# A change to a kernel

A Trainium2 kernel in raw Bass. Each change is traced through the code before it is run; then its result is given, and at the end why.

## The inputs

From the reference program:

~~~python
D_MODEL = 1024
BATCH = 1
SEQ = 512
DEPTH = 2
CTX_LEN = 256
GRID_W = 64
N_MIXERS = 2
N_CONV_LAYERS = (DEPTH + 1) // 2
N_RET_LAYERS = DEPTH // 2
CONV_WIDTH = 31
RET_HEADS = 4
RET_DK = D_MODEL // RET_HEADS
RET_DV = D_MODEL // RET_HEADS
RET_QK = RET_HEADS * RET_DK
RET_V = RET_HEADS * RET_DV
RET_IN = 2 * RET_QK + 3 * RET_V
RET_CHUNK = 128
FFN_DIM = ((8 * D_MODEL // 3 + 127) // 128) * 128
FFN_CONV_WIDTH = 3
ROPE_BASE = 10000.0
NORM_EPS = 1e-6
GN_EPS = 1e-5
kernel_name = "hybrid_conformer_retention_dit"
_drawn_inputs = setup_inputs
def setup_inputs(seed: int = 0) -> dict:
    key = jax.random.key(seed)
    ks = jax.random.split(key, 32)
    f32 = jnp.float32
    d, f = D_MODEL, FFN_DIM
    na, nb = N_CONV_LAYERS, N_RET_LAYERS
    def nrm(k, shape, scale):
        return jax.random.normal(k, shape, f32) * scale
    base_decay = jnp.asarray(np.log(-np.log(1.0 - 2.0 ** (-5.0 - np.arange(RET_HEADS)))), dtype=f32)
    return {
        "x": nrm(ks[0], (BATCH, SEQ, d), 1.0),
        "c": nrm(ks[1], (BATCH, d), 1.0),
        "ctx": nrm(ks[2], (BATCH, CTX_LEN, d), 1.0),
        "c_ctx": nrm(ks[3], (d,), 1.0),
        "ada_w": nrm(ks[4], (DEPTH, d, 6 * d), 0.5 * d ** -0.5),
        "ada_b": nrm(ks[5], (DEPTH, 6 * d), 0.01),
        "norm1_g": 1.0 + nrm(ks[6], (DEPTH, d), 0.02),
        "norm2_g": 1.0 + nrm(ks[7], (DEPTH, d), 0.02),
        "conv_pw1_w": nrm(ks[8], (na, d, 2 * d), d ** -0.5),
        "conv_pw1_b": nrm(ks[9], (na, 2 * d), 0.01),
        "conv_dw_w": nrm(ks[10], (na, CONV_WIDTH, d), CONV_WIDTH ** -0.5),
        "conv_dw_b": nrm(ks[11], (na, d), 0.01),
        "conv_ln_g": 1.0 + nrm(ks[12], (na, d), 0.02),
        "conv_ln_b": nrm(ks[13], (na, d), 0.01),
        "conv_pw2_w": nrm(ks[14], (na, d, d), d ** -0.5),
        "conv_pw2_b": nrm(ks[15], (na, d), 0.01),
        "ret_w_in": nrm(ks[16], (nb, d, RET_IN), d ** -0.5),
        "ret_w_out": nrm(ks[17], (nb, RET_V, d), RET_V ** -0.5),
        "ret_decay_f": base_decay[None, :] + nrm(ks[18], (nb, RET_HEADS), 0.01),
        "ret_decay_b": base_decay[None, :] + nrm(ks[19], (nb, RET_HEADS), 0.01),
        "ret_gn_f": 1.0 + nrm(ks[20], (nb, RET_V), 0.02),
        "ret_gn_b": 1.0 + nrm(ks[21], (nb, RET_V), 0.02),
        "ffn_w_in": nrm(ks[22], (DEPTH, d, 2 * f), d ** -0.5),
        "ffn_dw_w": nrm(ks[23], (DEPTH, FFN_CONV_WIDTH, f), FFN_CONV_WIDTH ** -0.5),
        "ffn_dw_b": nrm(ks[24], (DEPTH, f), 0.01),
        "ffn_w_out": nrm(ks[25], (DEPTH, f, d), f ** -0.5),
        "final_g": 1.0 + nrm(ks[26], (d,), 0.02),
    }
def setup_inputs(seed=0):
    import zlib
    import numpy as np
    out = dict(_drawn_inputs(seed))
    spreads = {}
    factors = {'ada_b': 2.978,
     'norm1_g': 5.068,
     'norm2_g': 6.264,
     'conv_pw1_b': 8.0,
     'conv_dw_b': 8.0,
     'conv_ln_g': 8.0,
     'conv_ln_b': 8.0,
     'conv_pw2_b': 8.0,
     'ret_gn_f': 8.0,
     'ret_gn_b': 8.0,
     'ffn_dw_b': 8.0,
     'final_g': 2.792}
    for name, (base, spread) in spreads.items():
        noise = np.random.default_rng([zlib.crc32(name.encode()), seed]).standard_normal(out[name].shape)
        drawn = base * np.exp(spread * noise) if base else spread * noise
        out[name] = __import__('jax').numpy.asarray(drawn.astype(out[name].dtype))
    for name, factor in factors.items():
        out[name] = (out[name] * factor).astype(out[name].dtype)
    return out
~~~

## The kernel

This version passes the check below. Parts that the changes do not touch are left out, as marked.

~~~python
from contextlib import ExitStack
import concourse.bass as bass
from concourse import mybir
F32 = mybir.dt.float32
F32R = mybir.dt.float32r
ALU = mybir.AluOpType
ACT = mybir.ActivationFunctionType
ds = bass.ds
P = 128
D = 1024
KT = D // P
LAT, CTX = 512, 256
# ... lines 13 to 29 left out
RING = 4
PW1, PW2 = 0, KT
FFN0 = PW2 + KT // 2
FFN_BLOCKS = FT + 4 * len(CHUNKS)
RET = FFN0 + FFN_BLOCKS
RET_OUT = RET + 5 * HEADS
# ... lines 36 to 38 left out
NORM_PARTS = [3, 3, 3, 3, 2, 2]
PARTS_BEFORE = [sum(NORM_PARTS[:n]) for n in range(7)]
# ... lines 41 to 84 left out
def backbone(nc, x, c, ctx_tok, c_ctx, ada_w, ada_b, norm1_g, norm2_g, pw1_w, pw1_b, dw_w, dw_b, ln_g, ln_b,
             pw2_w, pw2_b, ret_w_in, ret_w_out, decay_f, decay_b, gn_f, gn_b, ffn_w_in, ffn_dw_w, ffn_dw_b,
             ffn_w_out, final_g, eye, ages, tri_low, tri_up, rope_row, rope_col, token_cols, out):
    with ExitStack() as stack:
        def sb(name, shape, dt=F32, where=stack):
            return where.enter_context(nc.sbuf_tensor(name, shape, dt))
        def sem(name):
            return stack.enter_context(nc.semaphore(name))
# ... lines 93 to 115 left out
        tcol = sb("tcol", [P, 6])
# ... lines 117 to 133 left out
        with ExitStack() as ph:
# ... lines 135 to 141 left out
            decay = sb("decay", [P, 2, LAT], F32, ph)
            iota = sb("iota", [P, LAT], F32, ph)
# ... lines 144 to 155 left out
        norm_buf = [tmp[:, 0], tmp[:, 1], sq[:, 0], sq[:, 1]]
        q_dec = tmp[:, 0:2, :].rearrange("p a b -> p (a b)")[:, 0:2 * LAT].rearrange("p (a b) -> p a b", a=2)
        rot = tmp[:, 0:2, :].rearrange("p a b -> p (a b)")[:, 2 * LAT:3 * LAT]
        cosd = rstd[:, 0:LAT]
        gate = sq[:, 0:2, :].rearrange("p a b -> p (a b)")[:, 0:LT * DH].rearrange("p (a b) -> p a b", a=LT)
        gn_row = sq[:, 0:2, :].rearrange("p a b -> p (a b)")[:, LT * DH:LT * DH + 2 * DH].rearrange(
            "p (a b) -> p a b", a=2)
        kctx = scores[:, 0, 0:4 * DH].rearrange("p (d t v) -> p d t v", d=2, t=CT)
        vctx = scores[:, 1, 0:2 * DH].rearrange("p (t v) -> p t v", t=CT)
        xin = conv[:, :, :].rearrange("p a b -> p (a b)")[:, 0:6 * D].rearrange("p (t d) -> p t d", t=6)
        prow = tmp[:, :, :].rearrange("p a b -> p (a b)")[:, 0:768].rearrange("p (a b) -> p a b", b=P)
        otok = conv[:, :, :].rearrange("p a b -> p (a b)")[:, 0:LT * D].rearrange("p (t d) -> p t d", t=LT)
        ps = stack.enter_context(nc.psum_tensor("ps", [P, 8, 512], F32))
        raw_ready = [sem(f"raw_ready{r}") for r in range(RING)]
        hi_ready = sem("hi_ready")
        lo_ready = sem("lo_ready")
# ... lines 172 to 177 stand in the diff
        tokens_in = [sem("tokens_in0"), sem("tokens_in1"), sem("tokens_in2")]
        ada_first_in = [sem(f"ada_first_in{g}") for g in range(4)]
        part_done = sem("part_done")
        stat_sq = sem("stat_sq")
        stat_used = sem("stat_used")
        filled = sem("filled")
        par_T = sem("par_T")
        par_ready = sem("par_ready")
        silu_c_ready = sem("silu_c_ready")
        ada_in = [sem("ada_in0"), sem("ada_in1")]
        ada_done = sem("ada_done")
        ada_row_ready = sem("ada_row_ready")
        ada_T = sem("ada_T")
        mod_sum = sem("mod_sum")
        mod_ready = sem("mod_ready")
        xT_done = sem("xT_done")
# ... lines 194 to 207 left out
        h_lo_ready = sem("h_lo_ready")
# ... lines 209 to 224 left out
        age_ready = sem("age_ready")
# ... lines 226 to 246 left out
        def stat_bank(norm, t):
            bank = (1, 4, 5)[t] if norm < 2 else 6 + (PARTS_BEFORE[norm] + t) % 2
# ... lines 249 to 261 left out
        @block.sync
        def _(sp):
            for n, (lo, rows, src) in enumerate([
                    (0, 96, ada_b.rearrange("l (t p) -> (l t) p", p=P)),
                    (NORM1, 16, norm1_g.rearrange("l (t p) -> (l t) p", p=P)),
                    (NORM2, 16, norm2_g.rearrange("l (t p) -> (l t) p", p=P)),
                    (PW1_B, 16, pw1_b.rearrange("l (t p) -> (l t) p", p=P)),
                    (DW_B, 8, dw_b.rearrange("l (t p) -> (l t) p", p=P)),
                    (LN_G, 8, ln_g.rearrange("l (t p) -> (l t) p", p=P)),
                    (LN_B, 8, ln_b.rearrange("l (t p) -> (l t) p", p=P)),
                    (PW2_B, 8, pw2_b.rearrange("l (t p) -> (l t) p", p=P)),
                    (FFN_DW_B, 44, ffn_dw_b.rearrange("l (t p) -> (l t) p", p=P)),
                    (FINAL_G, 8, final_g.rearrange("(t p) -> t p", p=P)),
                    (C_COL, 8, c.rearrange("b (t p) -> (b t) p", p=P)),
                    (C_COL + 8, 8, c_ctx.rearrange("(t p) -> t p", p=P)),
                    (DW_W, 128, dw_w[0].rearrange("k (t p) -> (k t) p", p=P)[0:128]),
                    (DW_W + 128, 120, dw_w[0].rearrange("k (t p) -> (k t) p", p=P)[128:248]),
# ... lines 279 to 285 stand in the diff
                             (decay_log[:, 0:HEADS], decay_f.to_broadcast([P, HEADS])),
                             (decay_log[:, HEADS:], decay_b.to_broadcast([P, HEADS]))):
                sp.dma_start(dst, src).then_inc(consts_in, 16)
            def load(unit, r, src):
                if not (isinstance(unit, int) and unit < RING):
                    sp.wait_ge(lo_ready, unit - (RING - 1))
                k = src.shape[0] // P
                sp.dma_start(w_raw[:, r, 0:k * P].rearrange("p (k n) -> p k n", n=P),
                             src.rearrange("(k p) n -> p k n", p=P)).then_inc(raw_ready[r], 16)
            def load_pairs(first, w, half, n):
                def body(i):
                    for q in range(2):
                        for h in range(2):
                            load(2 * first + 4 * i + 2 * q + h, 2 * q + h,
                                 w[:, ds(i * (2 * P) + (q * P + h * half), P)])
                if first == PW1:
                    body(0)
                with sp.Fori(1 if first == PW1 else 0, n // 2) as i:
                    body(i)
            def load_cols(first, w, n):
                with sp.Fori(0, n // 2) as i:
# ... lines 307 to 316 left out
            sp.wait_ge(ada_done, 4)
# ... lines 318 to 320 left out
            for h in range(HEADS):
                for part in range(5):
                    for u in range(2):
                        unit = 2 * (RET + 5 * h + part) + u
# ... lines 325 to 327 left out
            for t in range(2):
                for jj in range(KT // 2):
                    n = 4 * t + jj
                    sp.wait_ge(slot_read[n % 2], (S_OUT + n) // 2 + 1)
                    cols = slice(2 * jj * P, 2 * (jj + 1) * P)
                    sp.dma_start(out[0].rearrange("(t p) d -> p t d", p=P)[:, 2 * t:2 * t + 2, cols],
                                 otok[:, 2 * t:2 * t + 2, cols]).then_inc(stored, 16)
            sp.wait_ge(stored, 16 * KT)
        @block.gpsimd
        def _(pool):
            nc.gpsimd.memset(mean_of[:], 1.0 / D).then_inc(filled, 1)
            nc.gpsimd.memset(eps[:, 0:1], NORM_EPS).then_inc(filled, 1)
            nc.gpsimd.memset(eps[:, 1:2], GN_EPS).then_inc(filled, 1)
            nc.gpsimd.memset(silu_c[:], 0.0).then_inc(filled, 1)
            def load_group(layer, col, done):
                for half in range(2):
                    pool.wait_ge(ada_done, done + half)
                    rows = slice(half * D // 2, (half + 1) * D // 2)
                    pool.dma_start(ada[:, half], ada_w[layer][rows, ds(col, GROUP * P)]
                                   .rearrange("(k p) n -> p k n", p=P)).then_inc(ada_in[half], 16)
            for m in range(4):
                for half in range(2):
# ... lines 350 to 356 stand in the diff
            with pool.Fori(0, KT) as i:
                load_group(0, i * (GROUP * P) + 4 * GROUP * P, 4 * i + 7)
                load_group(1, i * (GROUP * P), 4 * i + 9)
            with pool.Fori(0, 4) as i:
                load_group(1, i * (GROUP * P) + KT * GROUP * P, 2 * i + 39)
            for h in range(HEADS):
                if h == 0:
                    pool.wait_ge(h_lo_ready, KT * PARTS_BEFORE[4])
                    for dst, src in ((iota, ages), (tlow, tri_low), (tup, tri_up)):
                        pool.dma_start(dst[:], src).then_inc(ages_in, 16)
                else:
                    pool.wait_ge(y_step, 3 * h)
                for n, g in enumerate((gn_f, gn_b)):
                    pool.dma_start(gn_row[:, n, :], g[:, h * DH:(h + 1) * DH].to_broadcast([P, DH])) \
                        .then_inc(gn_in, 16)
        @block.tensor
        def _(pe):
# ... lines 374 to 381 left out
            def unit_product(unit, r, kt, src, streams, ready=None, done=unit_done, ks=None):
                s_hi, s_lo = src
# ... lines 384 to 396 left out
            def pair_block(blk, q, s, half, src, both, ready):
                slot_free(s, half)
                for h in range(2):
# ... lines 400 to 402 left out
                    unit_product(2 * blk + h, 2 * q + h, KT, src, streams, ready)
            def sum_squares(norm, t):
                g = PARTS_BEFORE[norm] + t
# ... lines 406 to 408 left out
            def sum_tiles(norm, t, n_at, steps, src):
                for n in range(steps):
                    pe.wait_ge(stat_sq, n_at + n + 1)
                    tiles = src(n)
# ... lines 413 to 416 left out
            def full_units(unit, s, n, kt, src, both, ready, middle=None):
                def streams(u):
                    return [(slot((s + u) % 2, 0), LATS)] + ([(slot((s + u) % 2, 2)[:, 0:CTX], CTXS)] if both else [])
                for u in range(2):
                    slot_free(s + u, None)
                    unit_product(unit + u, u, kt, src, streams(u), ready, None, range(kt - 2))
                if middle is not None:
                    middle()
                for u in range(2):
                    unit_product(unit + u, u, kt, src, streams(u), ready, unit_done, range(kt - 2, kt))
                for u in range(2, n):
                    slot_free(s + u, None)
                    unit_product(unit + u, u % RING, kt, src, streams(u))
            def out_phase(blk, s, kt, src, both, ready):
                full_units(2 * blk, s, KT, kt, src, both, ready)
# ... lines 432 to 436 left out
            def by_parts(unit, s, kt, src, parts, norm):
                for t in range(parts):
                    for i in range(4):
                        n = 4 * t + i
                        part_slot_free(s, n)
                        unit_product(unit + i, i, kt, src, [(slot((s + n) % 2, n // 2 % 3)[:, 0:PART], part(t))],
# ... lines 443 to 445 left out
            def out_phase_norm(blk, s, kt, src, both, ready, norm, middle=None):
                full_units(2 * blk, s, FULL, kt, src, both, ready, middle)
                by_parts(2 * blk + FULL, s + FULL, kt, src, 3 if both else 2, norm)
# ... lines 449 to 465 left out
                    pe.wait_ge(mod_sum, m)
                for t in range(GROUP):
                    o = nc.tensor.transpose(ps[:, 7, t * P:(t + 1) * P], ada_row(m)[:, t * P:(t + 1) * P], ident[:])
                o.then_inc(ada_T, 1)
            def token_transposes(t):
                pe.wait_ge(tokens_in[t], 32)
                for jj in range(KT // 2):
                    s = S_XT + 4 * t + jj
                    slot_free(s, None)
                    for a in range(2):
                        for tt in range(2):
                            m = nc.tensor.transpose(slot(s % 2, 0)[:, a * PART + tt * P:a * PART + (tt + 1) * P],
                                                    xin[:, 2 * t + tt, (2 * jj + a) * P:(2 * jj + a + 1) * P], ident[:])
                    m.then_inc(xT_done, 1)
            def token_squares(t):
                sum_tiles(0, t, 4 * t, 4, lambda n: [first_squares(t, n)[:, a, :] for a in range(2)])
# ... lines 482 to 488 stand in the diff
            m.then_inc(par_T, 1)
# ... lines 490 to 498 stand in the diff
                ada_transposes(m - 1)
            ada_transposes(3)
            def conv_taps(b, p):
                n = b + S_PW1 // 2
                pe.wait_ge(slot_read[1], n)
                pe.wait_ge(diag_ready, b + 1)
                pe.wait_ge(u_lo_ready, b + 1)
                for k in range(PE_TAPS):
                    for a, u in ((diag_hi, u_hi), (diag_hi, u_lo), (diag_lo, u_hi)):
                        first, last = k == 0 and a is diag_hi and u is u_hi, k == PE_TAPS - 1 and a is diag_lo
                        mm(slot(1, 0), a[:, p, k, :], u[:, k:k + LAT], first, last)
                        m = mm(slot(1, 2)[:, 0:CTX], a[:, p, k, :], u[:, CTX_OUT + k:OUTW + k], first, last)
                m.then_inc(conv_done, 1)
            def pw1_body(i):
                for q in range(2):
                    b = 2 * i + q
                    pe.wait_ge(slot_read[0], b + S_PW1 // 2)
                    if isinstance(i, int) and b == 0:
                        for t in range(3):
                            if t == 2:
                                ada_products(4)
                            for h in range(2):
                                o = slot(0, 2)[:, h * CTX:(h + 1) * CTX] if t == 2 else slot(0, h)[:, part(t)]
                                unit_product(h, h, KT, (H_hi, H_lo), [(o, part(t))], (h_lo_ready, KT * t),
# ... lines 523 to 553 left out
            src = (H_hi, H_lo)
            for t in range(3):
                for i in range(4):
                    n = 4 * t + i
                    part_slot_free(S_PW2, n)
                    unit_product(2 * PW2 + i, i, KT, src, [(slot(n % 2, n // 2 % 3)[:, 0:PART], part(t))],
                                 (h_lo_ready, KT * (PARTS_BEFORE[1] + t)), unit_done if t == 2 else part_done)
# ... lines 561 to 564 left out
            by_parts(2 * PW2 + FULL, S_PW2 + 12, KT, src, 3, 2)
            def ffn(blk, s, layer, both):
# ... lines 567 to 570 left out
                for q, t in order:
                    if t == 0:
                        slot_free(s + q, None)
                    for h in range(2):
                        o = slot(q, 2)[:, h * CTX:(h + 1) * CTX] if t == 2 else slot(q, h)[:, part(t)]
                        unit_product(2 * blk + 2 * q + h, 2 * q + h, KT, H, [(o, part(t))],
                                     (h_lo_ready, KT * (PARTS_BEFORE[norm] + t)) if q == 0 else None,
# ... lines 578 to 615 left out
            h_at = KT * PARTS_BEFORE[3]
            for h in range(HEADS):
                blk, s = RET + 5 * h, S_RET + HEAD_USES * h
                slot_free(s, None)
                for t in range(1 if h else 2):
                    for u in range(2):
                        toks = LATS if h else part(t)
                        unit_product(2 * blk + u, (2 * blk + u) % RING, KT, H2, [(slot(0, u)[:, toks], toks)],
                                     None if h else (h_lo_ready, h_at + KT * t), unit_done if h or t else None)
# ... lines 625 to 636 left out
                if h == 0:
                    pe.wait_ge(h_lo_ready, h_at + 3 * KT)
# ... lines 639 to 694 left out
        def _(act):
            A = nc.scalar.activation
            def split_hi(unit, r):
                if isinstance(unit, int):
                    if unit >= UNITS:
                        return
                    act.wait_ge(raw_ready[r], 16 * (unit // RING + 1))
                    if unit >= RING:
                        act.wait_ge(unit_done, unit - (RING - 1))
                A(w_hi[:, r, :], w_raw[:, r, :], ACT.Copy).then_inc(hi_ready, 1)
            def split_hi_at(base, i, off):
                unit = base + off
                if isinstance(i, int):
                    return split_hi(unit + 4 * i, unit % RING)
# ... lines 709 to 721 left out
            def root(norm, t):
                act.wait_ge(sq_summed, PARTS_BEFORE[norm] + t + 1)
                A(rstd[:, part(t)], stat_bank(norm, t), ACT.Sqrt, bias=eps[:, 0:1]).then_inc(std_ready, 1)
            def norm_hi(norm, t, tiles):
                n_at = KT * (PARTS_BEFORE[norm] + t)
# ... lines 727 to 745 left out
            def ada_copy(m):
                act.wait_ge(ada_done, 2 * m + 2)
                if not isinstance(m, int) or m:
                    act.wait_ge(ada_T, m)
                A(ada_row(m), ps[:, 6, :], ACT.Copy).then_inc(ada_row_ready, 1)
            for t in range(LT):
                act.dma_start(xin[:, t, :], x[0, t * P:(t + 1) * P, :]).then_inc(tokens_in[t // 2], 16)
            for t in range(CT):
                act.dma_start(xin[:, LT + t, :], ctx_tok[0, t * P:(t + 1) * P, :]).then_inc(tokens_in[2], 16)
            act.wait_ge(filled, 4)
            act.wait_ge(par_ready, 1)
            for v in range(2):
                A(silu_c[:, :, v], par[:, C_COL + 8 * v:C_COL + 8 * v + 8], ACT.Silu).then_inc(silu_c_ready, 1)
            def token_squares(t):
                for jj in range(KT // 2):
                    s = S_XT + 4 * t + jj
                    act.wait_ge(slot_read[s % 2], s // 2 + 1)
                    if jj >= 2:
                        act.wait_ge(stat_used, 3 * t + jj - 1)
                    A(first_squares(t, jj), X[:, 2 * jj:2 * jj + 2, part(t)], ACT.Square).then_inc(stat_sq, 1)
            token_squares(0)
            token_squares(1)
            root(0, 0)
            token_squares(2)
# ... lines 770 to 784 stand in the diff
                for q in range(2):
                    split_hi_at(2 * PW1, i, 2 * q + 3)
                    ada_copy(4 * i + (2 * q + 4))
                    split_hi_at(2 * PW1, i, 2 * q + 4)
                    act.wait_ge(unit_done, 4 * i + (2 * q + 2))
                    b = par[:, ds(2 * i + (PW1_B + KT + q), 1)]
                    A(rstd[:, LATS], bank(0, 1), ACT.Sigmoid, bias=b)
                    A(rstd[:, CTXS], bank(0, 2)[:, CTX:], ACT.Sigmoid, bias=b).then_inc(sig_ready, 1)
                    ada_copy(4 * i + (2 * q + 5))
                    for k in range(PE_TAPS):
                        A(diag_hi[:, q, k, :], ident[:], ACT.Copy, scale=tap_hi[:, ds(2 * i + (KT * k + q), 1)].bitcast(F32))
                        a = A(diag_lo[:, q, k, :], ident[:], ACT.Copy, scale=tap_lo[:, ds(2 * i + (KT * k + q), 1)])
                    a.then_inc(diag_ready, 1)
                    act.wait_ge(slot_read[0], 2 * i + (S_PW1 // 2 + q + 1))
                    if not (isinstance(i, int) and q == 0):
                        act.wait_ge(conv_done, 2 * i + q)
                    A(u_hi[:], upad[q], ACT.Copy).then_inc(u_hi_ready, 1)
# ... lines 802 to 804 left out
            ada_copy(20)
            split_hi(2 * PW2 + 3, 3)
            ada_copy(21)
# ... lines 808 to 840 left out
            def by_parts(unit, first, s, x_at, e0, parts, layer, gate_at, norm, done_at, beside, bias=False):
                for t in range(parts):
                    for i in range(4):
# ... lines 844 to 855 left out
                        if t == parts - 1 and (i < 3 or first == 0):
                            split_hi(unit + 4 + i, i)
# ... lines 858 to 870 left out
            def norm_end(unit, norm, t):
                split_hi(unit + 11, 3)
# ... lines 873 to 876 left out
            def out_phase_norm(blk, s, x_at, both, layer, gate_at, norm):
                for u in range(FULL):
                    p = u % 2
                    split_hi(2 * blk + u + 3, (u + 3) % RING)
# ... lines 881 to 885 left out
                split_hi(2 * blk + 7, 3)
# ... lines 887 to 890 left out
            def ln_steps(t, i):
                if t < 2:
                    norm_hi(1, t + 1, LN_TILES[i])
                if (t, i) in ((0, 1), (1, 1)):
                    ada_copy(22 + t)
# ... lines 896 to 898 left out
            def ffn(blk, s, layer, both, x_at):
                f = 0
                for c_no, n in enumerate(CHUNKS):
# ... lines 902 to 913 left out
                                a = A(tmp[:, q, CTXS], bank(q, 2)[:, CTX:], ACT.Identity, scale=w1, bias=b)
                            a.then_inc(g_first, 1)
                            w = TOK if both else LAT
                            act.wait_ge(g_taps, (8 if both else 4) * i + (taps_at(layer) + (4 if both else 2) * (f + q + 1)))
                            A(tmp[:, q, 0:w], tmp[:, q, 0:w], ACT.Silu).then_inc(g_silu, 1)
                            act.wait_ge(slot_read[q], i + (s // 2 + 1))
                            A(mid_hi[:, ds(2 * i + q, 1), 0:w], m32[:, q:q + 1, 0:w], ACT.Copy).then_inc(mid_hi_ready, 1)
                    if c_no == 0:
                        pairs(0)
                    with act.Fori(1 if c_no == 0 else 0, n // 2) as i:
                        pairs(i)
                    f += n
                    blk, s = blk + n, s + n
                    if c_no < len(CHUNKS) - 1:
                        out_phase(blk, s, x_at, both, layer, 40)
                    else:
# ... lines 930 to 935 stand in the diff
            for h in range(HEADS):
                for d in range(2):
                    A(zeta[:, h, d, :], tcol[:, 2 + 2 * d:4 + 2 * d], ACT.Exp,
                      scale=lgam[:, HEADS * d + h:HEADS * d + h + 1]).then_inc(zeta_ready, 1)
            def y_parts(h):
                act.wait_ge(yT_done, h + 1)
                for f in range(2):
                    A(y_hi[:, 2 * h + f, :], ps[:, 6 + f, :], ACT.Copy).then_inc(y_hi_ready, 1)
            for h in range(HEADS):
                blk, s = RET + 5 * h, S_RET + HEAD_USES * h
                ab = slice(h, h + 1), slice(HEADS + h, HEADS + h + 1)
                u = 2 * blk
                if h:
                    split_hi(u + 3, (u + 3) % RING)
# ... lines 950 to 956 stand in the diff
                split_hi(u + 6, (u + 6) % RING)
                act.wait_ge(unit_done, 2 * (blk + 2) + 2)
                A(V[:].rearrange("p a b -> p (a b)"), ps[:, 0:2, :].rearrange("p a b -> p (a b)"), ACT.Copy)
                A(vctx.rearrange("p a b -> p (a b)"), ps[:, 2, :], ACT.Copy).then_inc(slot_read[0], 1)
                split_hi(u + 7, (u + 7) % RING)
                split_hi(u + 8, (u + 8) % RING)
                act.wait_ge(score_done, 7 * h + 1)
                A(state[:].rearrange("p d f v -> p (d f v)"), ps[:, 3:5, :].rearrange("p a b -> p (a b)"),
                  ACT.Copy).then_inc(slot_read[1], 1)
                act.wait_ge(score_read, LT * (h + 1))
                A(decay[:, 0, :], iota[:], ACT.Exp, scale=lgam[:, ab[0]], bias=lgam[:, ab[0]])
                A(decay[:, 1, :], iota[:], ACT.Exp, scale=ngam[:, ab[1]], bias=lgam512[:, ab[1]]).then_inc(decay_exp, 1)
                for d in range(2):
                    act.wait_ge(unit_done, 2 * (blk + 3 + d) + 2)
                    if 2 * h + d >= 1:
                        act.wait_ge(y_step, 3 * h + d)
                    A(gate.rearrange("p a b -> p (a b)"), ps[:, 0:2, :].rearrange("p a b -> p (a b)"), ACT.Silu) \
                        .then_inc(slot_read[0], 1)
                    if d == 0:
                        split_hi(u + 9, (u + 9) % RING)
                        split_hi(u + 10, (u + 10) % RING)
                    else:
                        split_hi(u + 11, (u + 11) % RING)
                        split_hi(u + 12, (u + 12) % RING)
# ... lines 981 to 994 left out
        def _(dve):
# ... lines 996 to 998 left out
            def split_lo(unit, r):
                if isinstance(unit, int) and unit >= UNITS:
                    return
                dve.wait_ge(hi_ready, unit + 1)
                v.tensor_tensor(w_lo[:, r, :], w_raw[:, r, :], w_hi[:, r, :].bitcast(F32), ALU.subtract) \
                    .then_inc(lo_ready, 1)
            def recip(norm, t):
                g = PARTS_BEFORE[norm] + t
# ... lines 1007 to 1016 left out
            def norm_scale(norm, t, tiles):
                for j in tiles:
                    b = norm_buf[j % 4][:, part(t)]
                    if j >= 4:
                        dve.wait_ge(h_lo_ready, KT * (PARTS_BEFORE[norm] + t) + j - 3)
# ... lines 1022 to 1028 left out
            def norm_lo(norm, t, tiles):
                for j in tiles:
                    dve.wait_ge(h_hi_ready, KT * (PARTS_BEFORE[norm] + t) + j + 1)
                    dst, b, hi = H_lo[:, j, part(t)], norm_buf[j % 4][:, part(t)], H_hi[:, j, part(t)].bitcast(F32)
                    if norm == 1:
                        o = v.tensor_tensor(dst, b, hi, ALU.subtract)
                    else:
                        o = v.scalar_tensor_tensor(dst, b, shift(norm, t, j), hi, ALU.add, ALU.subtract)
                    o.then_inc(h_lo_ready, 1)
# ... lines 1038 to 1045 left out
            def ada_sum(m, layer, g):
                dve.wait_ge(ada_T, m + 1)
                v.tensor_reduce(mod[:, layer, GROUP * g:GROUP * (g + 1), :],
                                ps[:, 7, :].rearrange("p (t j c) -> p t c j", j=4, c=32)[:, :, 0:2, :],
                                mybir.AxisListType.X, ALU.add).then_inc(mod_sum, 1)
            def modulation(m, layer, t0, t1, at):
                dve.wait_ge(mod_sum, m + 1)
                v.tensor_tensor(mod[:, layer, t0:t1, :], mod[:, layer, t0:t1, :],
                                two(par[:, ADA_B + 48 * layer + t0:ADA_B + 48 * layer + t1]), ALU.add) \
                    .then_inc(mod_ready, 1)
                at += 1
                dve.wait_ge(mod_ready, at)
                for sub, (col, g) in enumerate(((8, NORM1), (32, NORM2))):
                    if t0 <= col < t1:
                        v.scalar_tensor_tensor(gain[:, layer, sub], mod[:, layer, col:col + KT, :], 1.0,
                                               two(par[:, g + KT * layer:g + KT * (layer + 1)]), ALU.add, ALU.mult) \
                            .then_inc(mod_ready, 1)
# ... lines 1063 to 1065 left out
                    v.tensor_copy(par[:, 0:244], ps[:, 6, 0:244])
                    v.tensor_copy(par[:, 256:504], ps[:, 6, 256:504])
                    for layer in range(DEPTH):
                        o = v.tensor_copy(par[:, FFN_DW_W + P * layer:FFN_DW_W + P * layer + 66],
                                          ps[:, 7, P * layer:P * layer + 66])
                    o.then_inc(par_ready, 1)
                for jj in range(KT // 2):
                    s = S_XT + 4 * t + jj
                    dve.wait_ge(xT_done, s + 1)
                    v.tensor_copy(X[:, 2 * jj:2 * jj + 2, part(t)], bank(s % 2, 0).rearrange("p (a n) -> p a n", a=2)) \
                        .then_inc(slot_read[s % 2], 1)
            for p in range(2):
                dve.wait_ge(slot_read[p], S_PW1 // 2)
            dve.wait_ge(par_ready, 1)
            recip(0, 0)
            recip(0, 1)
# ... lines 1082 to 1099 stand in the diff
                    o = v.memset(b[:, lo:hi], 0.0)
            o.then_inc(padded, 1)
            def taps(b, ks):
                row = conv[:, b, 0:OUTW]
                for k in ks:
                    n = b * DVE_TAPS + k - PE_TAPS
                    w = par[:, DW_W + KT * k + b:DW_W + KT * k + b + 1]
                    if k == PE_TAPS:
                        o = v.tensor_scalar(row, upad[b % 2][:, k:k + OUTW], w, None, ALU.mult)
                    else:
                        dve.wait_ge(tap_done, n)
                        o = v.scalar_tensor_tensor(row, upad[b % 2][:, k:k + OUTW], w, row, ALU.mult, ALU.add)
                    o.then_inc(tap_done, 1)
            def merge(b):
                dve.wait_ge(conv_done, b + 1)
                dve.wait_ge(tap_done, DVE_TAPS * (b + 1))
# ... lines 1116 to 1119 left out
            for b in range(KT):
                split_lo(2 * b + 3, (2 * b + 3) % RING)
                split_lo(2 * b + 4, (2 * b + 4) % RING)
# ... lines 1123 to 1132 left out
                ada_sum(4 + 2 * b, 0, 4 + b)
# ... lines 1134 to 1137 left out
                v.tensor_tensor(u_lo[:], upad[b % 2], u_hi[:].bitcast(F32), ALU.subtract).then_inc(u_lo_ready, 1)
                ada_sum(5 + 2 * b, 1, b)
                taps(b, range(PE_TAPS + 11, TAPS))
            merge(KT - 1)
            ada_sum(20, 1, 8)
            split_lo(2 * PW2 + 3, 3)
            modulation(18, 0, 16, 48, 2)
            v.tensor_tensor(pw2_gb[:], mod[:, 0, 16:24, :], two(par[:, PW2_B:PW2_B + KT]), ALU.mult) \
                .then_inc(mod_ready, 1)
            def center(t):
                for j in range(KT):
                    last = j == KT - 1
                    mean = bank(0, 0)[:, part(t)] if t < 2 else bank(0, 2)[:, 0:PART]
                    v.tensor_tensor(conv_part(j, t), conv_part(j, t), mean, ALU.subtract) \
# ... lines 1152 to 1155 left out
            ada_sum(21, 1, 9)
# ... lines 1157 to 1178 left out
            def out_phase(blk, s, x_at, both):
                with dve.Fori(0, 2) as i:
                    for u in range(4):
                        split_lo(4 * i + (2 * blk + u + 3), (u + 3) % RING)
                        dve.wait_ge(x_updated, x_at - KT + 4 * i + (u + 1))
                        residual(s, x_at, i, u, both, ds(4 * i + u, 1))
            def by_parts(unit, first, s, x_at, e0, parts, norm, before, after):
                for t in range(parts):
                    for i in range(4):
# ... lines 1188 to 1193 left out
                        if t == parts - 1 and (i < 3 or first == 0):
                            split_lo(unit + 4 + i, i)
# ... lines 1196 to 1233 left out
            def out_phase_norm(blk, s, x_at, both, norm):
                for u in range(FULL):
                    split_lo(2 * blk + u + 3, (u + 3) % RING)
# ... lines 1237 to 1240 left out
                split_lo(2 * blk + 7, 3)
# ... lines 1242 to 1244 left out
                split_lo(2 * blk + 11, 3)
# ... lines 1246 to 1250 left out
            def ln_after(t, i):
                if t < 2:
                    norm_lo(1, t + 1, LN_TILES[i])
                if (t, i) in ((0, 2), (1, 2)):
                    ada_sum(22 + t, 1, 10 + t)
                if (t, i) == (1, 3):
                    modulation(23, 1, 0, 48, 5)
# ... lines 1258 to 1260 left out
            split_lo(2 * PW2 + 11, 3)
            norm_end(2, 2)
            def ffn(blk, s, layer, both, x_at):
# ... lines 1264 to 1266 left out
                for c_no, n in enumerate(CHUNKS):
                    def pairs(i):
                        for q in range(2):
                            if not (isinstance(i, int) and q == 0):
                                split_lo(4 * i + (2 * blk + 2 * q + 3), (2 * q + 3) % RING)
                            split_lo(4 * i + (2 * blk + 2 * q + 4), (2 * q + 4) % RING)
# ... lines 1273 to 1290 left out
                            v.tensor_tensor(mid_lo[:, ds(2 * i + q, 1), 0:w], m32[:, q:q + 1, 0:w],
                                            mid_hi[:, ds(2 * i + q, 1), 0:w].bitcast(F32), ALU.subtract) \
# ... lines 1293 to 1310 left out
            def rotate(p, dst, scale, n, frees=None):
                for f in range(2):
# ... lines 1313 to 1319 left out
                    src = bank(p, f)
                    v.scalar_tensor_tensor(grid(cosd), grid(src), scale, cs[0], ALU.mult, ALU.mult).then_inc(rot_step, 1)
                    for a in range(2):
                        to, frm = slice(64 * a, 64 * a + 64), slice(64 - 64 * a, 128 - 64 * a)
                        o = v.scalar_tensor_tensor(grid(rot, to), grid(src, frm), scale, cs[1][to], ALU.mult, ALU.mult)
                        if f == 1 and a == 1 and frees is not None:
                            o.then_inc(slot_read[p], 1)
                            dve.wait_ge(slot_read[p], frees)
                        else:
                            o.then_inc(rot_step, 1)
                            dve.wait_ge(rot_step, n_at + 2 + a)
                    v.tensor_tensor(dst[:, f, :], cosd, rot, ALU.add).then_inc(rot_step, 1)
            def y_parts(h):
                dve.wait_ge(y_hi_ready, 2 * h + 2)
                for f in range(2):
                    v.tensor_tensor(y_lo[:, 2 * h + f, :], ps[:, 6 + f, :], y_hi[:, 2 * h + f, :].bitcast(F32),
                                    ALU.subtract).then_inc(y_lo_ready, 1)
            for h in range(HEADS):
                blk, s = RET + 5 * h, S_RET + HEAD_USES * h
# ... lines 1339 to 1355 stand in the diff
                split_lo(u + 6, (u + 6) % RING)
                dve.wait_ge(decay_exp, 2 * h + 1)
                v.tensor_tensor(decay[:, 0, 0:P], decay[:, 0, 0:P], tup[:], ALU.mult)
                v.tensor_tensor(decay[:, 1, LAT - P:LAT], decay[:, 1, LAT - P:LAT], tlow[:], ALU.mult) \
                    .then_inc(decay_ready, 1)
                dve.wait_ge(unit_done, 2 * (blk + 1) + 2)
                if h == 0:
                    dve.wait_ge(zeta_ready, 2 * HEADS)
                rotate(1, kT, 1.0, 15 * h + 7)
                for t in range(CT):
                    for d in range(2):
                        o = v.tensor_scalar(kctx[:, d, t, :], bank(1, 2)[:, t * DH:(t + 1) * DH], zeta[:, h, d, t:t + 1],
                                            None, ALU.mult)
                o.then_inc(slot_read[1], 1)
                split_lo(u + 7, (u + 7) % RING)
                split_lo(u + 8, (u + 8) % RING)
                for j in range(LT):
# ... lines 1373 to 1378 left out
                    v.tensor_tensor(scores[:, 0, at0:at0 + LAT - j * P], b[:, j * P:], decay[:, 0, 0:LAT - j * P], ALU.mult)
                    v.tensor_tensor(scores[:, 1, at1:at1 + (j + 1) * P], b[:, 0:(j + 1) * P],
                                    decay[:, 1, LAT - (j + 1) * P:], ALU.mult).then_inc(score_read, 1)
                dve.wait_ge(decay_exp, 2 * h + 2)
                dve.wait_ge(rot_step, 15 * h + 15)
                for d, dst in enumerate((q_dec, kT[:])):
                    v.tensor_tensor(dst, qT[:], decay[:, d, :].unsqueeze(1).to_broadcast([P, 2, LAT]), ALU.mult) \
                        .then_inc(qdec_ready, 1)
                for d in range(2):
                    n = 2 * h + d
                    if d == 0:
                        split_lo(u + 9, (u + 9) % RING)
                        split_lo(u + 10, (u + 10) % RING)
                    else:
                        split_lo(u + 11, (u + 11) % RING)
                        split_lo(u + 12, (u + 12) % RING)
# ... lines 1395 to 1413 left out
                    for i in range(LT):
                        o_i = ps[:, 3 + i // 2, (i % 2) * DH:(i % 2 + 1) * DH]
                        o = v.tensor_scalar(dst[:, i, :], o_i, gn_mv[:, i, 0:1], gn_mv[:, i, 1:2], ALU.subtract, ALU.mult)
# ... lines 1417 to 1469 left out
~~~

## The check

Each version is built for the chip and then run in the instruction-level simulator with its race detector on. The run must end, and the outputs must be finite and agree with the reference within bounds. A version can fail by a data race, a semaphore race, a deadlock, NaN or inf, wrong values, a read of memory that it has not written, or a refusal by the build. The simulator fills memory that was never written with NaN and refuses most reads of bytes that still belong to an earlier tile.

## Change 1, to the kernel above

~~~diff
--- before.py
+++ after.py
@@ -172,6 +172,7 @@
         unit_done = sem("unit_done")
         slot_read = [sem("slot_read0"), sem("slot_read1")]
         par_rows = sem("par_rows")
+        tap_rows = sem("tap_rows")
         consts_in = sem("consts_in")
         eye_in = sem("eye_in")
         ages_in = sem("ages_in")
@@ -279,7 +280,7 @@
                     (FFN_DW_W, 66, ffn_dw_w[0].rearrange("k (t p) -> (k t) p", p=P)),
                     (FFN_DW_W + 128, 66, ffn_dw_w[1].rearrange("k (t p) -> (k t) p", p=P))]):
                 r0 = lo % P
-                sp.dma_start(prow[r0:r0 + rows, lo // P, :], src).then_inc(par_rows, 16)
+                sp.dma_start(prow[r0:r0 + rows, lo // P, :], src).then_inc(par_rows if n < 12 else tap_rows, 16)
                 if n == 0:
                     sp.dma_start(ident[:], eye).then_inc(eye_in, 16)
             for dst, src in ((rrow[:], rope_row), (rcol[:], rope_col), (tcol[:], token_cols),
@@ -350,7 +351,7 @@
                     if m == 3:
                         pool.wait_ge(ada_done, half + 1)
                     if m == 0 and half:
-                        pool.wait_ge(par_rows, 16 * 16)
+                        pool.wait_ge(par_rows, 16 * 12)
                     rows = slice(half * D // 2, (half + 1) * D // 2)
                     pool.dma_start(ada_first[m][:, half], ada_w[0][rows, m * GROUP * P:(m + 1) * GROUP * P]
                                    .rearrange("(k p) n -> p k n", p=P)).then_inc(ada_first_in[m], 16)
@@ -482,7 +483,8 @@
             pe.wait_ge(eye_in, 16)
             token_transposes(0)
             token_transposes(1)
-            pe.wait_ge(par_rows, 16 * 16)
+            pe.wait_ge(par_rows, 16 * 12)
+            pe.wait_ge(tap_rows, 16 * 4)
             for j, rows in enumerate((128, 116, 128, 120, 66, 66)):
                 m = nc.tensor.transpose(ps[:, 6 + j // 4, (j % 4) * P:(j % 4) * P + rows], prow[0:rows, j, :],
                                         ident[0:rows, 0:rows])
@@ -490,9 +492,9 @@
             pe.wait_ge(filled, 4)
             token_squares(0)
             token_transposes(2)
-            token_squares(1)
             pe.wait_ge(silu_c_ready, 2)
             ada_products(0)
+            token_squares(1)
             token_squares(2)
             for m in range(1, 4):
                 ada_products(m)
@@ -770,15 +772,15 @@
             root(0, 1)
             ada_copy(0)
             root(0, 2)
-            ada_copy(1)
+            for m in range(1, 4):
+                ada_copy(m)
             split_hi(0, 0)
             split_hi(1, 1)
-            ada_copy(2)
-            split_hi(2, 2)
-            ada_copy(3)
             A(tap_hi[:], par[:, DW_W:DW_W + PE_TAPS * KT], ACT.Copy).then_inc(taps_split, 1)
             for t in range(3):
                 norm_hi(0, t, range(KT))
+                if t == 0:
+                    split_hi(2, 2)
             act.wait_ge(taps_split, 2)
             act.wait_ge(h_lo_ready, 3 * KT)
             def pw1_body(i):
@@ -930,6 +932,7 @@
                         out_phase_norm(blk, s, x_at, both, layer, 40, 3 + 2 * layer)
                     blk, s, x_at = blk + 4, s + KT, x_at + KT
             ffn(FFN0, S_FFN0, 0, True, X_FFN0)
+            split_hi(2 * RET + 4, (2 * RET + 4) % RING)
             act.wait_ge(consts_in, 16 * 5)
             A(ngam[:], decay_log[:], ACT.Exp).then_inc(lg_step, 1)
             act.wait_ge(lg_step, 2)
@@ -950,7 +953,8 @@
                 act.wait_ge(age_ready, 2 * h + 2)
                 A(decay[:, 0, :], decay[:, 0, :], ACT.Exp, scale=lgam[:, ab[0]])
                 A(decay[:, 1, :], decay[:, 1, :], ACT.Exp, scale=ngam[:, ab[1]]).then_inc(decay_exp, 1)
-                split_hi(u + 4, (u + 4) % RING)
+                if h:
+                    split_hi(u + 4, (u + 4) % RING)
                 split_hi(u + 5, (u + 5) % RING)
                 if h:
                     y_parts(h - 1)
@@ -1082,18 +1086,19 @@
             ada_sum(0, 0, 0)
             recip(0, 2)
             ada_sum(1, 0, 1)
+            ada_sum(2, 0, 2)
+            ada_sum(3, 0, 3)
+            modulation(3, 0, 0, 16, 0)
             split_lo(0, 0)
             split_lo(1, 1)
-            ada_sum(2, 0, 2)
-            split_lo(2, 2)
-            ada_sum(3, 0, 3)
-            modulation(3, 0, 0, 16, 0)
             dve.wait_ge(taps_split, 1)
             v.tensor_tensor(tap_lo[:], par[:, DW_W:DW_W + PE_TAPS * KT], tap_hi[:].bitcast(F32), ALU.subtract) \
                 .then_inc(taps_split, 1)
             dve.wait_ge(mod_ready, 2)
             for t in range(3):
                 normed(0, t)
+                if t == 0:
+                    split_lo(2, 2)
             dve.wait_ge(h_lo_ready, 3 * KT)
             for b in upad:
                 for lo, hi in ((0, PAD), (PAD + LAT, CTX_PAD), (CTX_PAD + CTX, PADW)):
@@ -1339,17 +1344,22 @@
                 u = 2 * blk
                 if h:
                     split_lo(u + 3, (u + 3) % RING)
-                if h == 0:
-                    dve.wait_ge(ages_in, 16 * 3)
+                def ages_of_keys():
+                    v.tensor_scalar(decay[:, 0, :], iota[:], tcol[:, 0:1], 0.0, ALU.subtract, ALU.max).then_inc(age_ready, 1)
+                    v.tensor_scalar(decay[:, 1, :], iota[:], tcol[:, 1:2], 0.0, ALU.subtract, ALU.min).then_inc(age_ready, 1)
                 if h:
                     dve.wait_ge(qdec_ready, 2 * h)
-                v.tensor_scalar(decay[:, 0, :], iota[:], tcol[:, 0:1], 0.0, ALU.subtract, ALU.max).then_inc(age_ready, 1)
-                v.tensor_scalar(decay[:, 1, :], iota[:], tcol[:, 1:2], 0.0, ALU.subtract, ALU.min).then_inc(age_ready, 1)
+                    ages_of_keys()
                 split_lo(u + 4, (u + 4) % RING)
                 dve.wait_ge(unit_done, 2 * blk + 2)
                 if h:
                     dve.wait_ge(yT_done, h)
+                if h == 0:
+                    dve.wait_ge(h_lo_ready, KT * PARTS_BEFORE[4])
                 rotate(0, qT, DH ** -0.5, 15 * h, s // 2 + 1)
+                if h == 0:
+                    dve.wait_ge(ages_in, 16 * 3)
+                    ages_of_keys()
                 split_lo(u + 5, (u + 5) % RING)
                 if h:
                     y_parts(h - 1)
~~~

### Trace

1. The hunks, in order.
- New semaphore `tap_rows`.
- SP: the `prow` DMAs with `n < 12` increment `par_rows`, the others `tap_rows`.
- Pool: the wait before the second half of `ada_first[0]` goes from 16 * 16 to 16 * 12.
- PE: `par_rows` 192 and `tap_rows` 64 are waited for before the parameter transposes (banks 6, 7).
- PE: `ada_products(0)` (bank 6) moves ahead of `token_squares(1)` (its stat bank is 4).
- ACT: `ada_copy(1..3)` become contiguous, then `split_hi(0)`, `split_hi(1)`; `split_hi(2, 2)` goes after `norm_hi(0, 0, ...)`.
- ACT: `split_hi(2 * RET + 4)` is hoisted out of head 0, ahead of `consts_in`.
- DVE: `ada_sum(2)`, `ada_sum(3)` and `modulation` come before `split_lo(0)`; `split_lo(2, 2)` follows `normed(0, 0)`.
- DVE, head 0: the ages of `decay` move behind `rotate(0, ...)`, with a new wait on `h_lo_ready`.

2. Semaphore totals. The list has ada_b, norm1, norm2, pw1_b, dw_b, ln_g, ln_b, pw2_b, ffn_dw_b, final_g, c, c_ctx: indices 0 to 11, so 12 * 16 = 192. DW_W twice and FFN_DW_W twice are 12 to 15, so 4 * 16 = 64. Each wait asks for the full total of its semaphore, so no partial completion can meet it; the Trainium skill's DMA page says that only the full count means that the data has landed. Between them the two PE waits cover all 16 writers of `prow`.

3. Does Pool lose an order it needs? It now may write `ada_first[0][:, 1]` while the last four `prow` transfers are in flight. The definition of `ada_first` is left out. If that half lay over `prow`, the earlier wait would not have protected it either, since it waited only for the loads and not for `par_T`, the transposes that read `prow`. So the old wait was not guarding `prow` bytes, and the lower value exposes none.

4. PE start. Does `ada_products(0)` block anything that it needs? It follows `silu_c_ready` 2. ACT issues both Silu instructions before any `token_squares`, after `filled` 4 and `par_ready` 1. `par_ready` comes from the last DVE parameter copy, after `par_T`. PE has already issued those transposes. The weights come from Pool, whose half 1 needs only `par_rows` 192. Nothing here waits for `sq_summed` or for `token_squares(1)`.

5. Bank 6 held parameter rows 0 to 3. They are read by `v.tensor_copy(par[:, 0:244], ps[:, 6, 0:244])` and its neighbour, which come before the `par_ready` increment on DVE's queue, so overwriting bank 6 after `silu_c_ready` is ordered. ACT's `token_squares(1)` at `jj` 2 waits for `stat_used` 4, and PE reaches `token_squares(1)` right after `ada_products(0)`. The sum order remains 0, 1, 2, so the counts of `stat_sq` and `sq_summed` keep their meaning.

6. The modulation ring, by hand. ACT: root(0,1), copy 0 (`ada_done` 2), root(0,2) (`sq_summed` 3), copy 1 (`ada_done` 4, `ada_T` 1), copy 2 (6 and 2), copy 3 (8 and 3). PE: products 0, squares 1 and 2, products 1, transposes 0, products 2, transposes 1, products 3, transposes 2, transposes 3. Transposes m wait for `mod_sum` m where that wait applies. DVE sums 0, 1, 2, 3 in that order, each needing `ada_T` m + 1.

7. Is there a cycle? Transposes 3 need `mod_sum` 3 from `ada_sum(2)`, which needs `ada_T` 3 from transposes 2, and those need `mod_sum` 2 from `ada_sum(1)`. DVE no longer has `split_lo(0)` among the sums, so it does not wait there for an ACT split that now follows copy 3. Both queues were moved together. Pool's `m == 3` loads need `ada_done` 1 and 2, both from products 0. The chain closes.

8. Splits 0 to 2. `hi_ready` reaches 1, 2 after copy 3, then 3 after `norm_hi(0, 0, range(KT))`. DVE's `split_lo(2)` waits for `hi_ready` 3 after `normed(0, 0)`. ACT's `norm_hi(0, 0)` needs part 0 from DVE, which DVE delivers first. So neither waits on something behind itself. Units still split in the order 0, 1, 2, so the `lo_ready` numbering holds; `raw_ready[2]` asks 16 from SP's `body(0)`. In `pw1_body` unit 3 comes next. `tap_hi` still precedes DVE's wait for `taps_split` 1, and `mod_ready` 2 is still waited for before `normed`.

9. The hoisted `split_hi`. Let u = 2 * RET. It waits for `unit_done` u + 1, so unit u must finish, at t = 1 on PE. That needs `lo_ready` u + 1 and norm 3 parts 0 and 1. In the last layer-0 output phase, `by_parts` splits `unit + 4 + i`, units u to u + 3 with `split_lo(2 * blk + 11, 3)`, on DVE inside `ffn`. The norm work also belongs there, though lines 1246 to 1250 are left out.

10. DVE's `lgam` work before the heads (partly left out) may wait for ACT's first `lg_step`, now behind this split. PE's unit u needs no `lgam`, so ACT's split is released without it. SP's raw load of u + 4 needs `lo_ready` u + 1, available as well. The ring number (2 * RET + 4) % RING equals the old one, and head 0 skips the old call, so `hi_ready` counts once.

11. Head 0 on DVE. `split_lo(u + 4)` needs `hi_ready` u + 5, supplied before ACT waits for `age_ready` 2. Left in its old place behind that wait, ACT would have deadlocked against the moved ages; the hoist closes that. Then `unit_done` u + 2, `rotate`, ages, `age_ready` 2, ACT's exponentials, `split_hi(u + 5)`, `split_lo(u + 5)`.

12. Does `rotate` write shared bytes too early? `rot` lies in `tmp` (a `norm_buf`) and `cosd` in `rstd`. The old `ages_in` wait implied Pool's `h_lo_ready` KT * PARTS_BEFORE[4] = 8 * 12 = 96. The new explicit wait asks exactly 96, all of norm 3; `norm_lo` follows ACT's `h_hi_ready`, so ACT's reads are finished too. `iota` is first read by `ages_of_keys`, after `ages_in` 48. `tup` and `tlow` are read later still. Later heads keep `qdec_ready` ahead of their ages.

13. The forecast is a pass. The riskiest new access is `rotate` writing `tmp` and `rstd` before `ages_in`; `dve.wait_ge(h_lo_ready, KT * PARTS_BEFORE[4])` closes it. The riskiest wait is ACT's for `age_ready`, closed by the hoisted split. Left-out definitions of `ada_first` and `normed` leave a small doubt.

Verdict before the run: it passes the check (chance of passing: 90 in 100).

### Result

The version passed the check.

## Why change 1 passed

A near version failed with a semaphore race:

~~~text
SemaphoreRace: Pool (I-817) waits for semaphore $109 par_rows >= 192, which can be met by SP (I-52) (incremented it to 16), SP (I-54) (incremented it to 32), SP (I-55) (incremented it to 48), SP (I-56) (incremented it to 64), SP (I-57) (incremented it to 80), SP (I-58) (incremented it to 96), SP (I-59) (incremented it to 112), SP (I-60) (incremented it to 128), SP (I-61) (incremented it to 144), SP (I-62) (incremented it to 160), SP (I-63) (incremented it to 176), SP (I-64) (incremented it to 192) and also by SP (I-57) (incremented it to 80), SP (I-58) (incremented it to 96), SP (I-59) (incremented it to 112), SP (I-60) (incremented it to 128), SP (I-61) (incremented it to 144), SP (I-62) (i [cut]
~~~

From that version to this one (the hunks that bear on the fault; 6 others are left out):

~~~diff
--- before.py
+++ after.py
@@ -173,4 +173,5 @@
         slot_read = [sem("slot_read0"), sem("slot_read1")]
         par_rows = sem("par_rows")
+        tap_rows = sem("tap_rows")
         consts_in = sem("consts_in")
         eye_in = sem("eye_in")
@@ -280,5 +281,5 @@
                     (FFN_DW_W + 128, 66, ffn_dw_w[1].rearrange("k (t p) -> (k t) p", p=P))]):
                 r0 = lo % P
-                sp.dma_start(prow[r0:r0 + rows, lo // P, :], src).then_inc(par_rows, 16)
+                sp.dma_start(prow[r0:r0 + rows, lo // P, :], src).then_inc(par_rows if n < 12 else tap_rows, 16)
                 if n == 0:
                     sp.dma_start(ident[:], eye).then_inc(eye_in, 16)
@@ -483,5 +484,6 @@
             token_transposes(0)
             token_transposes(1)
-            pe.wait_ge(par_rows, 16 * 16)
+            pe.wait_ge(par_rows, 16 * 12)
+            pe.wait_ge(tap_rows, 16 * 4)
             for j, rows in enumerate((128, 116, 128, 120, 66, 66)):
                 m = nc.tensor.transpose(ps[:, 6 + j // 4, (j % 4) * P:(j % 4) * P + rows], prow[0:rows, j, :],
~~~

The easiest place to break is Pool's lowered wait, `pool.wait_ge(par_rows, 16 * 12)`. `prow` is filled by sixteen DMAs, n = 0 to 15, each adding 16. Here `then_inc(par_rows if n < 12 else tap_rows, 16)` gives `par_rows` exactly twelve contributors, 12 * 16 = 192, and `tap_rows` four, 64. Each wait asks for its semaphore's whole total, so only one set of increments can meet it. PE waits for both totals before its `prow` transposes.

The near version already had Pool's 192, but all sixteen DMAs still incremented `par_rows`, whose total is 256. Its message names Pool (I-817) waiting for 192, met by I-52 and I-54 to I-64 and also by a set that begins with I-57; the rest is cut. Any twelve completions would do, so the wait identified no particular loads. The rule is the message's, and the DMA page agrees: completion is not FIFO per issuing engine, and DMAs sharing a semaphore can fill each other's count. In the kernel before the change, Pool's wait was the full 256, which made it unambiguous.

The reordered queues hold too: `split_hi(2 * RET + 4, ...)` precedes ACT's wait for `age_ready`, and `dve.wait_ge(h_lo_ready, KT * PARTS_BEFORE[4])`, which is 8 * 12 = 96, keeps the order that the moved `ages_in` wait implied. No chip run is shown.

The trace in hindsight. The forecast was right, and step 2 decided it: it counted the indices 0 to 11 and 12 to 15, got 192 and 64, and saw that each wait takes a whole total, which is what the near version lacked. Steps 9 to 11 rightly showed that the hoisted split avoids a cycle with `age_ready`, and step 12's 96 is correct. Step 3 rested on the left-out definition of `ada_first`, step 4 on the left-out body of `ada_products`, and step 9 partly on left-out norm lines; the pass settles those doubts for the simulator.

To carry over. When a wait on a semaphore shared by several DMAs is lowered below the total, check that every other increment of that semaphore is ordered after the wait or after the increments that the wait counts, since DMAs need not complete in issue order; giving the rest their own semaphore makes the lower count unambiguous.
